# A change to a kernel

A Trainium2 kernel in raw Bass. Each change is traced through the code before it is run; then its result is given, and at the end why.

## The inputs

From the reference program:

~~~python
D_MODEL = 1024
BATCH = 1
SEQ = 1024
DEPTH = 1
DEC_BATCH = 8
DEC_SEQ = 1
PAST_LEN = 256
PAGE_SIZE = 128
HEAD_DIM = 64
DIL_PAIRS = ((128, 1), (512, 4), (2048, 16))
N_DIL = 3
H_G = D_MODEL // 256
N_A_HEADS = N_DIL * H_G
H_B = D_MODEL // 128
A_W = N_A_HEADS * HEAD_DIM
B_W = H_B * HEAD_DIM
N_IN = 3 * A_W + 3 * B_W + 2 * D_MODEL
BLK = 128
Q_BLK = 128
ALIBI_MAX = 8.0
SB_BIAS_INIT = -6.0
N_GROUPS = 4
E_PER = 8
N_EXPERTS = N_GROUPS * E_PER
TOP_K = 2
D_EXPERT = D_MODEL // 2
PLE_DIM = 256
EPS = 1e-6
kernel_name = 'dilated_stickbreak_hmoe_decoder_step'
_drawn_inputs = setup_inputs
def setup_inputs(seed: int = 0) -> dict:
    key = jax.random.key(seed)
    ks = iter(jax.random.split(key, 40))
    nrm = lambda shape, scale: jax.random.normal(next(ks), shape, jnp.float32) * scale
    gain = lambda shape: 1.0 + nrm(shape, 0.02)
    n_pages = PAST_LEN // PAGE_SIZE
    used = DEC_BATCH * n_pages
    n_pool = used + max(1, used // 4)
    page_table = jax.random.permutation(next(ks), n_pool)[:used].reshape(DEC_BATCH, n_pages).astype(jnp.int32)
    return {
        'x_prompt': nrm((BATCH, SEQ, D_MODEL), 1.0),
        'x_sample': nrm((DEC_BATCH, DEC_SEQ, D_MODEL), 1.0),
        'cache_win1': nrm((DEPTH, DEC_BATCH, min(DIL_PAIRS[0][0], PAST_LEN), 2, H_G, HEAD_DIM), 1.0),
        'cache_win2': nrm((DEPTH, DEC_BATCH, min(DIL_PAIRS[1][0], PAST_LEN), 2, H_G, HEAD_DIM), 1.0),
        'cache_win3': nrm((DEPTH, DEC_BATCH, min(DIL_PAIRS[2][0], PAST_LEN), 2, H_G, HEAD_DIM), 1.0),
        'cache_sb': nrm((DEPTH, n_pool, PAGE_SIZE, 2, H_B, HEAD_DIM), 1.0),
        'page_table': page_table,
        'p_prompt': nrm((DEPTH, BATCH, SEQ, PLE_DIM), 1.0),
        'p_sample': nrm((DEPTH, DEC_BATCH, DEC_SEQ, PLE_DIM), 1.0),
        'g_mix': gain((DEPTH, D_MODEL)),
        'w_in': nrm((DEPTH, D_MODEL, N_IN), D_MODEL ** -0.5),
        'w_oa': nrm((DEPTH, H_G * HEAD_DIM, D_MODEL), (H_G * HEAD_DIM) ** -0.5),
        'w_ob': nrm((DEPTH, B_W, D_MODEL), B_W ** -0.5),
        'b_sb': SB_BIAS_INIT + nrm((DEPTH, H_B), 0.5),
        'w_out': nrm((DEPTH, D_MODEL, D_MODEL), D_MODEL ** -0.5),
        'g_moe': gain((DEPTH, D_MODEL)),
        'w_rg': nrm((DEPTH, D_MODEL, N_GROUPS), D_MODEL ** -0.5),
        'b_rg': nrm((DEPTH, N_GROUPS), 0.01),
        'w_re': nrm((DEPTH, D_MODEL, N_GROUPS * E_PER), D_MODEL ** -0.5),
        'b_re': nrm((DEPTH, N_GROUPS * E_PER), 0.01),
        'w_up': nrm((DEPTH, N_EXPERTS, D_MODEL, D_EXPERT), D_MODEL ** -0.5),
        'w_gate': nrm((DEPTH, N_EXPERTS, D_MODEL, D_EXPERT), D_MODEL ** -0.5),
        'w_down': nrm((DEPTH, N_EXPERTS, D_EXPERT, D_MODEL), D_EXPERT ** -0.5),
        'g_ple': gain((DEPTH, D_MODEL)),
        'w_pg': nrm((DEPTH, D_MODEL, D_MODEL), D_MODEL ** -0.5),
        'w_pp': nrm((DEPTH, PLE_DIM, D_MODEL), PLE_DIM ** -0.5),
        'g_final': gain((D_MODEL,)),
    }
def setup_inputs(seed=0):
    import zlib
    import numpy as np
    out = dict(_drawn_inputs(seed))
    spreads = {}
    factors = {'g_mix': 2.838,
     'b_sb': 2.972,
     'b_rg': 24.183,
     'b_re': 13.815,
     'g_ple': 59.159,
     'g_final': 7.838,
     'cache_sb': 8.0,
     'g_moe': 3.97}
    for name, (base, spread) in spreads.items():
        noise = np.random.default_rng([zlib.crc32(name.encode()), seed]).standard_normal(out[name].shape)
        drawn = base * np.exp(spread * noise) if base else spread * noise
        out[name] = __import__('jax').numpy.asarray(drawn.astype(out[name].dtype))
    for name, factor in factors.items():
        out[name] = (out[name] * factor).astype(out[name].dtype)
    return out
~~~

## The kernel

This version passes the check below. Parts that the changes do not touch are left out, as marked.

~~~python
from contextlib import ExitStack
import concourse.bass as bass
from concourse import mybir
F32 = mybir.dt.float32
F32R = mybir.dt.float32r
I32 = mybir.dt.int32
ALU = mybir.AluOpType
ACT = mybir.ActivationFunctionType
AX = mybir.AxisListType.X
P = 128
D = 1024
KD = D // P
SEQ = 1024
DEC = 8
NT = SEQ + DEC
QT = SEQ // P
# ... lines 17 to 19 left out
DIL = ((128, 1), (512, 4), (2048, 16))
A_W = N_DIL * H_G * HD
B_W = H_B * HD
# ... lines 23 to 25 left out
CA, CB = A_W // P, B_W // P
NSPLIT = 3
NS = NT // NSPLIT
# ... lines 29 to 37 left out
ASG = 2 * NT
# ... lines 39 to 47 left out
def need(eng, sem, value):
    if not isinstance(value, int) or value > 0:
        eng.wait_ge(sem, value)
def looped(eng, n, step):
    step(0)
    with eng.Fori(1, n) as it:
        step(it)
# ... lines 55 to 59 left out
def rows(t):
    return P if t < QT else DEC
def products(pe, out, w_high, w_low, m_high, m_low, first, last):
    pe.matmul(out, w_low, m_high, start=first, stop=False)
    pe.matmul(out, w_high, m_low, start=False, stop=False)
    return pe.matmul(out, w_high, m_high, start=False, stop=last)
def norm_in(nc, g, x_of):
    ctx = ExitStack()
    with ctx:
        sb = lambda n, s, d=F32: ctx.enter_context(nc.sbuf_tensor(n, s, d))
        sem = lambda n: ctx.enter_context(nc.semaphore(n))
# ... lines 71 to 78 left out
        tp = [ctx.enter_context(nc.psum_tensor(f"n_tp{j}", [P, KD, P], F32)) for j in range(2)]
        x_in = [sem(f"n_x_in{j}") for j in range(R)]
        gm_in, ssq, mean, root, inv, scaled, turned, stored = map(sem, (
# ... lines 82 to 84 left out
        def _(sp):
            with nc.allow_non_contiguous_dma(reason="1024 gains, once"):
                sp.dma_start(gm[:, :], g["g_mix"].rearrange("a (k p) -> p (a k)", p=P)).then_inc(gm_in, 16)
            for t in range(TT):
                if t >= R:
                    sp.wait_ge(scaled, t - R + 1)
                sp.dma_start(xt[0:rows(t), t % R, :], x_of(t)).then_inc(x_in[t % R], 16)
        @block.scalar
        def _(act):
            for t in range(TT):
                r = rows(t)
# ... lines 96 to 103 left out
        def _(dve):
            dve.wait_ge(gm_in, 16)
            for t in range(TT + 1):
                if t < TT:
                    r = rows(t)
                    dve.wait_ge(ssq, t + 1)
                    dve.tensor_scalar(rt[0:r, t:t + 1], ss[0:r, t:t + 1], 1.0 / D, EPS, ALU.mult,
                                      ALU.add).then_inc(mean, 1)
                    dve.wait_ge(root, t + 1)
                    dve.reciprocal(rstd[0:r, t:t + 1], rt[0:r, t:t + 1]).then_inc(inv, 1)
                    dve.wait_ge(inv, t + 1)
                    if t >= 2:
                        dve.wait_ge(turned, t - 1)
                    dve.tensor_scalar(xn[0:r, t % 2, :], xt[0:r, t % R, :], rstd[0:r, t:t + 1], None,
                                      ALU.mult).then_inc(scaled, 1)
                if t >= 1:
                    u = t - 1
                    r = rows(u)
                    dve.wait_ge(turned, u + 1)
                    dve.tensor_tensor(g["u"][:, :, u * P:u * P + r], tp[u % 2][:, :, 0:r],
                                      gm[:, :].unsqueeze(2).to_broadcast([P, KD, r]),
                                      ALU.mult).then_inc(stored, 1)
        @block.tensor
        def _(pe):
            pe.wait_ge(g["ident_set"], 2)
            for t in range(TT):
                r = rows(t)
                pe.wait_ge(scaled, t + 1)
                if t >= 2:
                    pe.wait_ge(stored, t - 1)
                for k in range(KD):
                    last = pe.transpose(tp[t % 2][:, k, 0:r], xn[0:r, t % 2, k * P:(k + 1) * P],
                                        g["ident"][0:r, 0:r])
                last.then_inc(turned, 1)
        @block.gpsimd
        def _(pool):
            pool.memset(g["ident"][:, :], 0.0).then_inc(g["ident_set"], 1)
            pool.wait_ge(g["ident_set"], 1)
            pool.affine_select(out=g["ident"][:, :], in_=g["ident"][:, :], compare_op=ALU.not_equal, fill=1.0,
                               base=0, pattern=[[-1, P]], channel_multiplier=1).then_inc(g["ident_set"], 1)
def project(nc, g):
    ctx = ExitStack()
    with ctx:
        sb = lambda n, s, d=F32: ctx.enter_context(nc.sbuf_tensor(n, s, d))
        sem = lambda n: ctx.enter_context(nc.semaphore(n))
        w = sb("p_w", [P, 2, KD, P])
        wh = sb("p_wh", [P, 2, KD, P], F32R)
        wl = sb("p_wl", [P, 2, KD, P], F32R)
        zc = sb("p_zc", [P, 2, NT])
# ... lines 153 to 209 stand in the diff
                act.wait_ge(w_in[b], it * 16 + 16)
                need(act, acc_full, (it - 1) * 2 * NSPLIT + (b + 1) * NSPLIT)
                act.activation(wh[:, b, :, :], w[:, b, :, :], ACT.Copy).then_inc(wh_full, 1)
            cut(0, 0)
# ... lines 214 to 270 stand in the diff
    def unit(it, j, lag):
        p_, x = (it, j - lag) if j >= lag else (it - 1, j - lag + size)
        return p_, x // QT, x % QT, it * size + (j - lag)
    def there(it, j, lag):
        return not isinstance(it, int) or 0 <= it * size + j - lag < n * size
    def passes(eng, step, lag):
        for j in range(size):
            step(0, j)
        with eng.Fori(1, n) as it:
            for j in range(size):
                step(it, j)
        for j in range(lag):
            step(n, j)
    return unit, passes, there
def window_rows(g):
    ztok = g["ztok"]
    GW = H_G * HD
    jobs = [(f"win{x + 1}", min(DIL[x][0], SEQ), A_W + x * GW, 2 * A_W + x * GW, GW) for x in range(N_DIL)]
    jobs.append(("sb", SEQ, 3 * A_W + B_W, 3 * A_W + 2 * B_W, B_W))
    moves = []
    for name, m, kc, vc, width in jobs:
        for group, lo, hi in (("prompt", SEQ - m, SEQ), ("sample", SEQ, NT)):
            dst = g["out_" + name + "_" + group]
            for x, c in enumerate((kc, vc)):
                moves.append((dst[:, x, :], ztok[lo:hi, c:c + width]))
    return moves
def stick_and_gates(nc, g, c0):
    ctx = ExitStack()
    with ctx:
        sb = lambda n, s, d=F32: ctx.enter_context(nc.sbuf_tensor(n, s, d))
        sem = lambda n: ctx.enter_context(nc.semaphore(n))
        ps = lambda n, s: ctx.enter_context(nc.psum_tensor(n, s, F32))
        ORDER = (7, 0, 6, 1, 5, 2, 4, 3)
        PAIRS = H_B // 2
        STEPS = PAIRS * QT
        U = 2 * STEPS
        ZB, WB, HALF = 7, 3, 512
        FOLD, EXP, SCAN, RISE, TURN, VALUES, EVICT = 1, 2, 3, 4, 5, 6, 7
        LAST = U + EVICT
        CH = 2 * KD - c0
        M = KD * 3
        CHUNK = M * NSPLIT
        q = (g["opening"]["q"], g["opening"]["q1"])
# ... lines 314 to 317 left out
        z = sb("s_z", [P, ZB, SEQ])
        w = sb("s_w", [P, WB, SEQ])
        r = (g["opening"]["r0"], sb("s_r", [P, SEQ]))
        aT = sb("s_aT", [P, 2, SEQ])
# ... lines 322 to 325 left out
        S = ps("s_S", [P, 2, HALF])
        tp = [ps(f"s_tp{j}", [P, 512]) for j in range(2)]
        O = [ps(f"s_O{j}", [P, 512]) for j in range(2)]
        acc = [ps(f"s_g_acc{j}", [P, 512]) for j in range(2)]
        const, kept = sem("s_const"), sem("s_kept")
        s_full, z_full, masked, r_full, w_full, e_full, t_full, cum_full, al_full, a_full = map(sem, (
            "s_s_full", "s_z_full", "s_masked", "s_r_full", "s_w_full", "s_e_full", "s_t_full",
            "s_cum_full", "s_al_full", "s_a_full"))
        tp_full, tp_read, o_full, o_read = map(sem, ("s_tp_full", "s_tp_read", "s_o_full", "s_o_read"))
# ... lines 335 to 337 left out
        gwh_full, gwl_full, acc_full, gate_full = map(sem, ("s_wh_full", "s_wl_full", "s_acc_full", "s_gate_full"))
        ident, zT, ztok, obT, uh, ul, gT = (g[n] for n in ("ident", "zT", "ztok", "obT", "uh", "ul", "gT"))
        CQ, CK, COLV = 3 * CA, 3 * CA + CB, 3 * A_W + 2 * B_W
        ztv = ztok[0:SEQ, :].rearrange("(t p) n -> p t n", p=P)
        win_v = g["w_in"].rearrange("a (k p) n -> p (a k) n", p=P)
# ... lines 343 to 357 left out
        first, count, n_tp = {}, {}, 0
        for s in range(LAST + 1):
            if live(s, TURN):
                u = s - TURN
                first[u], count[u] = n_tp, len(turn_groups(unit(u)[2] + 1))
# ... lines 363 to 370 left out
        evict_at = [min(done_at((n + 1) * M) + (n >= 8), LAST) for n in range(CH * NSPLIT)]
# ... lines 372 to 374 left out
        def _(sp):
            def load(p_):
                b = p_ % 2
                need(sp, o_full, (p_ - 1) * QT)
                sp.dma_start(q[b][:, :], zT[CQ + p_, :, 0:SEQ]).then_inc(qkv_in[b], 16)
                sp.dma_start(k[b][:, :], zT[CK + p_, :, 0:SEQ]).then_inc(qkv_in[b], 16)
                sp.dma_start(v[b][:, :, :], ztv[:, :, COLV + p_ * P:COLV + (p_ + 1) * P]).then_inc(qkv_in[b], 16)
                sp.dma_start(bias[b][:, :], g["b_sb"][:, 2 * p_:2 * p_ + 2].broadcast_to([P, 2])).then_inc(qkv_in[b], 16)
            def load_gate(c):
                need(sp, gwl_full, c)
                sp.dma_start(gw[:, :, :], win_v[:, :, QKV + (c0 + c) * P:QKV + (c0 + c + 1) * P]).then_inc(gw_in, 16)
            load(1)
# ... lines 387 to 389 left out
            for s in range(LAST + 1):
                if s >= 3 and rows_out:
                    dst, src = rows_out.pop(0)
                    sp.dma_start(dst, src).then_inc(kept, 16)
# ... lines 394 to 396 left out
                if s >= VALUES and (s - VALUES) % (2 * QT) == 0 and 1 <= (s - VALUES) // (2 * QT) < PAIRS - 1:
                    load((s - VALUES) // (2 * QT) + 1)
                for c in range(CH):
                    if evict_at[c * NSPLIT + NSPLIT - 1] == s:
                        sp.wait_ge(gate_full, (c + 1) * NSPLIT)
# ... lines 402 to 404 left out
            sp.wait_ge(kept, n_kept)
        @block.tensor
        def _(pe):
# ... lines 408 to 417 left out
            def turn(u):
                pe.wait_ge(a_full, u + 1)
                for n, (t0, m) in enumerate(turn_groups(unit(u)[2] + 1)):
                    need(pe, tp_read, first[u] + n - 1)
                    for t in range(m):
                        last = pe.transpose(tp[(first[u] + n) % 2][:, t * P:(t + 1) * P],
                                            z[:, u % ZB, (t0 + t) * P:(t0 + t + 1) * P], ident[:, :])
                    last.then_inc(tp_full, 1)
            def values(st):
                p_, i = st // QT, ORDER[st % QT]
                u = 2 * st + 1
                pe.wait_ge(tp_read, first[u] + count[u])
# ... lines 430 to 436 left out
            def gates(m0, m1):
                for m in range(m0, m1):
                    grp, x = divmod(m, M)
                    c, s = divmod(grp, NSPLIT)
# ... lines 441 to 447 left out
                    last = pe.matmul(acc[grp % 2][:, 0:NS], lhs[:, c % 2, kk, :], rhs[:, kk, t], start=(x == 0),
                                     stop=(x == M - 1), skip_group_check=True)
                    if x == M - 1:
                        last.then_inc(acc_full, 1)
            for s in range(LAST + 1):
# ... lines 453 to 458 left out
                if live(s, TURN):
                    turn(s - TURN)
# ... lines 461 to 463 left out
        def _(act):
            act.preload_act_table_set("natural_log_exp_and_others")
            def cut(c):
                act.wait_ge(gw_in, 16 * (c + 1))
                need(act, acc_full, (c - 1) * NSPLIT)
                act.activation(gwh[:, c % 2, :, :], gw[:, :, :], ACT.Copy).then_inc(gwh_full, 1)
            def evict(grp):
                c, s = divmod(grp, NSPLIT)
                if s == 0:
                    need(act, g_out[c % 2], 16 * (c // 2))
                act.wait_ge(acc_full, grp + 1)
                act.activation(gate[:, c % 2, s * NS:(s + 1) * NS], acc[grp % 2][:, 0:NS], ACT.Copy).then_inc(gate_full, 1)
            for s in range(LAST + 1):
# ... lines 477 to 484 left out
                if s < U and piece(s // 2, s % 2) > 0:
                    st, c = divmod(s, 2)
                    n = piece(st, c)
                    for b in range(2):
                        u = 2 * st + b
                        act.wait_ge(s_full, z_first[st, c] + b + 1)
                        if c == 0 and u >= ZB:
                            act.wait_ge(tp_full, first[u - ZB] + count[u - ZB])
# ... lines 493 to 506 left out
                for grp in range(CH * NSPLIT):
# ... lines 508 to 517 left out
        def _(dve):
# ... lines 519 to 522 left out
            for s in range(LAST + 1):
# ... lines 524 to 556 left out
                if live(s, TURN):
                    u = s - TURN
                    need(dve, o_full, u // 2)
                    for n, (t0, m) in enumerate(turn_groups(unit(u)[2] + 1)):
                        dve.wait_ge(tp_full, first[u] + n + 1)
                        dve.tensor_copy(aT[:, u % 2, t0 * P:(t0 + m) * P],
                                        tp[(first[u] + n) % 2][:, 0:m * P]).then_inc(tp_read, 1)
def dilated(nc, g):
    ctx = ExitStack()
    with ctx:
        sb = lambda n, s, d=F32: ctx.enter_context(nc.sbuf_tensor("d_" + n, s, d))
        sem = lambda n: ctx.enter_context(nc.semaphore("d_" + n))
        ps = lambda n, s: ctx.enter_context(nc.psum_tensor("d_" + n, s, F32))
        PAIRS = H_G // 2
        STRIDE = DIL[1][1]
        UNITS = 2 * QT
        TOTAL = PAIRS * UNITS
# ... lines 574 to 600 left out
        at = lambda lag: {score_step(a) + lag: a for a in range(TOTAL)}
# ... lines 602 to 616 left out
        acc = sb("acc", [P, PAIRS, SEQ])
# ... lines 618 to 629 left out
        S = [[ps(f"S{n}{b}", [P, 512]) for b in range(2)] for n in range(2)]
        tp = [ps(f"tp{b}", [P, 512]) for b in range(2)]
# ... lines 632 to 636 left out
        drawn, kept, bias_step, bias_set = map(sem, ("drawn", "kept", "bias_step", "bias_set"))
        s_full, row_full, joint_step, nm_full, p_full, tp_full, o_full, oa_read, ob_read, fin = map(sem, (
            "s_full", "row_full", "joint_step", "nm_full", "p_full", "tp_full", "o_full", "oa_read",
            "ob_read", "fin"))
        nat_full, nat_kept, far_full, sum_full, total_step, inv_full, inv_kept = map(sem, (
# ... lines 642 to 649 left out
        ident, zT, ztok, oaT = g["ident"], g["zT"], g["ztok"], g["oaT"]
# ... lines 651 to 658 left out
        def load_qk(eng, p_, x):
            c = x * PAIRS + p_
            eng.dma_start(q[:, p_, x, :], zT[c, :, 0:SEQ]).then_inc(qk_in[p_][x], 16)
            eng.dma_start(k[:, p_, x, :], zT[CA + c, :, 0:SEQ]).then_inc(qk_in[p_][x], 16)
# ... lines 663 to 674 left out
        def _(sp):
# ... lines 676 to 681 left out
            def classes_out(p_, src, at, dst, out_sem, in_sem):
                for b in range(2):
                    sp.dma_start(classes(p_, at)[:, b, :, :], by_class(src, p_)[:, b, :, :]).then_inc(out_sem, 16)
                sp.wait_ge(out_sem, 32)
                sp.dma_start(dst, natural(p_, at)).then_inc(in_sem, 16)
            for x in range(N_DIL):
                load_qk(sp, 0, x)
            with nc.allow_non_contiguous_dma(reason="maxima and sums in another order"):
# ... lines 690 to 693 left out
                for p_ in range(PAIRS):
# ... lines 695 to 699 left out
                    for b in range(2):
                        sp.dma_start(inv[b * HD:(b + 1) * HD, p_, :],
                                     maxes[p_, 3, b, :].unsqueeze(0).broadcast_to([HD, SEQ])).then_inc(n_in[p_][1], 16)
        @block.gpsimd
        def _(pool):
            pool.iota(dist[:, :], pattern=[[-1, BAND]], base=P, channel_multiplier=1).then_inc(drawn, 1)
            pool.wait_ge(bias_step, 3)
            for x in range(N_DIL):
                pool.affine_select(out=md[:, x, :], in_=md[:, x, :], compare_op=ALU.is_ge, fill=NEG, base=P,
                                   pattern=[[-1, BAND]], channel_multiplier=1).then_inc(kept, 1)
            for x in range(2):
                pool.wait_ge(kept, x + 1)
                pool.affine_select(out=md[:, x, :], in_=md[:, x, :], compare_op=ALU.is_ge, fill=NEG,
                                   base=REACH[x] - P, pattern=[[1, BAND]], channel_multiplier=-1).then_inc(kept, 1)
        @block.tensor
        def _(pe):
# ... lines 716 to 729 left out
            def turn(a):
                p_, u = place(a)
                for b in range(2):
                    pe.wait_ge(p_full, 2 * a + b + 1)
                    need(pe, pT_full[b], a)
                    for t in range(width(u) // P):
                        c = START[u] + t * P
                        last = pe.transpose(tp[b][:, t * P:(t + 1) * P], row[:, b, c:c + P], ident[:, :])
                    last.then_inc(tp_full, 1)
# ... lines 739 to 773 left out
            def natural_rows(p_):
                pe.wait_ge(row_full, 2 * (p_ * UNITS + QT))
                pe.transpose(nat_ps, mst[:, p_, 0, :, :], ident[:, :]).then_inc(nat_full, 1)
            def far_maxima(p_):
                pe.wait_ge(m_in[p_][1], 16)
                pe.transpose(far_ps, mrows[:, p_, 1, :], ident[0:ROWS, 0:ROWS]).then_inc(far_full, 1)
            def far_sums(p_):
                pe.wait_ge(n_in[p_][0], 16)
                pe.transpose(sum_ps, drows[:, p_, 0, :], ident[0:ROWS, 0:ROWS]).then_inc(sum_full, 1)
            def inverse_rows(p_):
                pe.wait_ge(total_step, 2 * (p_ + 1))
                pe.transpose(inv_ps, total[:, p_, :, :], ident[:, :]).then_inc(inv_full, 1)
# ... lines 786 to 805 left out
        def _(act):
# ... lines 807 to 811 left out
            for s in range(LAST):
                if s in at_evict and place(at_evict[s])[1] < QT:
# ... lines 814 to 816 left out
                    act.activation(acc[:, p_, queries(u)], O[a % 2][:, 0:P], ACT.Copy).then_inc(oa_read, 1)
                if s in at_turn:
# ... lines 819 to 821 left out
                    act.wait_ge(tp_full, 2 * a + 2)
                    act.activation(pT[:, a % 2, 1, 0:n], tp[1][:, 0:n], ACT.Copy).then_inc(pT_full[1], 1)
# ... lines 824 to 832 left out
        def _(dve):
# ... lines 834 to 844 left out
            dve.wait_ge(kept, 5)
# ... lines 846 to 850 left out
            for s in range(LAST):
# ... lines 852 to 861 left out
                if s in at_turn:
# ... lines 863 to 865 left out
                    dve.wait_ge(tp_full, 2 * a + 1)
                    dve.tensor_copy(pT[:, a % 2, 0, 0:n], tp[0][:, 0:n]).then_inc(pT_full[0], 1)
                if s in at_score:
                    a = at_score[s]
                    p_, u = place(a)
                    for b in range(2):
                        dve.wait_ge(s_full, 2 * a + b + 1)
                        if p_:
                            dve.wait_ge(tp_full, 2 * (a - UNITS) + b + 1)
# ... lines 875 to 906 left out
                if s in at_done:
# ... lines 908 to 910 left out
                    dve.tensor_tensor(oaT[:, p_, 0:SEQ], acc[:, p_, :], inv[:, p_, :], ALU.mult).then_inc(fin, 1)
def decode_and_gates(nc, g, chunks):
    ctx = ExitStack()
    with ctx:
        sb = lambda n, s, d=F32: ctx.enter_context(nc.sbuf_tensor(n, s, d))
        sem = lambda n: ctx.enter_context(nc.semaphore(n))
        ps = lambda n, s: ctx.enter_context(nc.psum_tensor(n, s, F32))
# ... lines 918 to 923 left out
        GROUPS = chunks * NSPLIT
# ... lines 925 to 961 left out
        acc = [ps(f"g_acc{j}", [P, 512]) for j in range(3)]
# ... lines 963 to 968 left out
        cleared, kq_in, v_in, pool_step, bias_set, dve_step, scored, s_full, sT_full, row_full, p_full, pn_full, \
            pT_full, pT_read, oT_full, done = map(sem, (
# ... lines 971 to 973 left out
        table_in, ev_in, eq_in, ebias_in, multiplied, es_full, esT_full, z_full, w_full, t_full, \
            al_full, a_full, aT_full, aT_read, eoT_full = map(sem, (
# ... lines 976 to 978 left out
        ek_in = [sem(f"e_k_in{b}") for b in range(DEC)]
        gw_in = [sem(f"g_w_in{j}") for j in range(2)]
        g_out = [sem(f"g_g_out{j}") for j in range(2)]
        gwh_full, gwl_full, acc_full, gate_full = map(sem, ("g_wh_full", "g_wl_full", "g_acc_full", "g_gate_full"))
        pages = g["cache_sb"].rearrange("a n k c h d -> (a n) k c (h d)")
        n_pool = pages.shape[0]
        ident, ztok, oaT, obT, uh, ul, gT = (g[n] for n in ("ident", "ztok", "oaT", "obT", "uh", "ul", "gT"))
        win_v = g["w_in"].rearrange("a (k p) n -> p (a k) n", p=P)
        tok = ztok[SEQ:NT, :]
        block = ctx.enter_context(nc.Block())
        def cached(eng, dst, cache_at, x, done_sem):
            p0, n, step = ((0, P, 1), (0, N1, DIL[1][1]), (N1, N2, DIL[2][1]))[x]
            c = g[f"cache_win{x + 1}"]
            src = c[0, :, 0:n * step:step, cache_at, :, :].rearrange("b n h d -> n b (h d)")
            eng.dma_start(dst[p0:p0 + n, min(x, 1), :, :], src).then_inc(done_sem, 16)
        def own_row(eng, dst, own_at, x, done_sem):
# ... lines 995 to 997 left out
        def _(sp):
            def query(x):
                p0, n = ((0, P), (0, N1), (N1, N2))[x]
                q = tok[:, x * GW:(x + 1) * GW].unsqueeze(0)
                sp.dma_start(Q[p0:p0 + n, min(x, 1), :, :], q.broadcast_to([n, DEC, GW])).then_inc(kq_in, 16)
            def load_page(dst, b, x, at, done_sem):
# ... lines 1004 to 1034 left out
            sp.wait_ge(es_full, DEC * PG)
            sp.dma_start(o["q"][:, :], g["zT"][3 * CA, :, 0:SEQ]).then_inc(o["qkv_in"][0], 16)
# ... lines 1037 to 1269 left out
def merge(nc, g):
    ctx = ExitStack()
    with ctx:
        sb = lambda n, s, d=F32: ctx.enter_context(nc.sbuf_tensor(n, s, d))
        sem = lambda n: ctx.enter_context(nc.semaphore(n))
        KA, KB = 2, CB
        KO = KA + KB
        PASSES = KD // 2
# ... lines 1278 to 1286 left out
        bank = [[ctx.enter_context(nc.psum_tensor(f"m_{n}{j}", [P, 512], F32)) for n in ("ya", "yb")]
                for j in range(3)]
        w_in = [sem(f"m_w_in{j}") for j in range(2)]
        g_in = [sem(f"m_g_in{j}") for j in range(2)]
        full, wh_full, wl_full, oh_full, ol_full, sig_full, part_full, merged, mh_full, ml_full = map(sem, (
# ... lines 1292 to 1299 left out
        def _(sp):
            def load(it, b):
                f = it * 2 + b
                need(sp, wl_full, (it - 1) * 2 + b + 1)
                for lo, hi, t in ((0, KA, "w_oa"), (KA, KO, "w_ob")):
                    sp.dma_start(w[:, b, lo:hi, :], kp(t)[:, :, bass.ds(f * P, P)]).then_inc(w_in[b], 16)
                need(sp, part_full, ((it - 1) * U + (b + 1) * NSPLIT) * 2)
                for x in range(2):
                    sp.dma_start(gate[:, b, x, :], gT[bass.ds(f + x * KD, 1), :, :]
                                 .rearrange("a p n -> (a p) n")).then_inc(g_in[b], 16)
# ... lines 1310 to 1315 left out
        def _(pe):
            def step(it):
                for b in range(2):
                    pe.wait_ge(wl_full, it * 2 + b + 1)
                    for s in range(NSPLIT):
                        j = b * NSPLIT + s
                        need(pe, part_full, it * (2 * U) + (2 * j - 4))
                        t = slice(s * NS, (s + 1) * NS)
                        for k in range(KO):
                            if isinstance(it, int) and j == 0:
                                pe.wait_ge(ol_full, k + 1)
                            last = products(pe, bank[j % 3][k >= KA][:, 0:NS], wh[:, b, k, :], wl[:, b, k, :],
                                            oh[:, k, t], ol[:, k, t], k in (0, KA), k in (KA - 1, KO - 1))
                        last.then_inc(full, 1)
# ... lines 1330 to 1358 left out
        def _(dve):
# ... lines 1360 to 1367 left out
            def step(it, more=True):
                for b in range(2):
                    dve.wait_ge(sig_full, it * 2 + b + 1)
                    for s in range(NSPLIT):
                        j = b * NSPLIT + s
                        dve.wait_ge(full, it * U + j + 1)
                        need(dve, merged, it * U + (j - 1))
                        for x in range(2):
                            dve.tensor_tensor(part[:, j % 2, x, :], gate[:, b, x, s * NS:(s + 1) * NS],
                                              bank[j % 3][x][:, 0:NS], ALU.mult).then_inc(part_full, 1)
                    if more:
                        cut(it + 1, b)
                    for s in range(NSPLIT):
                        j = b * NSPLIT + s
                        dve.wait_ge(mh_full, it * U + (j + 1))
                        dve.tensor_tensor(place(mTl, it, b, s), summed[:, j, :], place(mTh, it, b, s), ALU.subtract)\
                            .then_inc(ml_full, 1)
# ... lines 1385 to 1387 left out
        def _(pool):
            def step(it):
                for j in range(U):
                    pool.wait_ge(part_full, it * (2 * U) + (2 * j + 2))
                    need(pool, ml_full, (it - 1) * U + (j + 1))
                    pool.tensor_tensor(summed[:, j, :], part[:, j % 2, 0, :], part[:, j % 2, 1, :],
                                       ALU.add).then_inc(merged, 1)
            looped(pool, PASSES, step)
def residual(nc, g, x_of):
    ctx = ExitStack()
    with ctx:
        sb = lambda n, s, d=F32: ctx.enter_context(nc.sbuf_tensor(n, s, d))
        sem = lambda n: ctx.enter_context(nc.semaphore(n))
        ps = lambda n, s: ctx.enter_context(nc.psum_tensor(n, s, F32))
        RING = 4
# ... lines 1403 to 1413 left out
        acc = [ps(f"r_acc{j}", [P, D]) for j in range(2)]
        tp = ps("r_tp", [P, KD, P])
        lg = ps("r_lg", [P, 64])
        w_in = [sem(f"r_w_in{j}") for j in range(RING)]
        wh_full, wl_full = sem("r_wh_full"), sem("r_wl_full")
        x_in = [sem(f"r_x_in{j}") for j in range(2)]
        small_in, acc_full, h_full, ssq, mean, root, inv, u2_full, tp_full, u2T_full, lg_full, lg_read, cleared = \
            map(sem, ("r_small_in", "r_acc_full", "r_h_full", "r_ssq", "r_mean", "r_root", "r_inv", "r_u2_full",
                      "r_tp_full", "r_u2T_full", "r_lg_full", "r_lg_read", "r_cleared"))
        u2, logit, mTh, mTl, ident = g["u2"], g["logit"], g["mTh"], g["mTl"], g["ident"]
# ... lines 1424 to 1527 left out
def route(nc, g):
    ctx = ExitStack()
    with ctx:
        sb = lambda n, s, d=F32: ctx.enter_context(nc.sbuf_tensor("t_" + n, s, d))
        sem = lambda n: ctx.enter_context(nc.semaphore("t_" + n))
# ... lines 1533 to 1536 left out
        el, a32, oh1, oh2, both, pos = (sb(n, T32) for n in ("el", "a32", "oh1", "oh2", "both", "pos"))
# ... lines 1538 to 1718 left out
def experts(nc, g):
    ctx = ExitStack()
    with ctx:
        sb = lambda n, s, d=F32: ctx.enter_context(nc.sbuf_tensor("x_" + n, s, d))
        sem = lambda n: ctx.enter_context(nc.semaphore("x_" + n))
        ps = lambda n, s: ctx.enter_context(nc.psum_tensor("x_" + n, s, F32))
# ... lines 1725 to 1738 left out
        gh_full, uh_full, gl_full, ul_full, x_clear = (g["x_" + n] for n in ("gh_full", "uh_full", "gl_full", "ul_full", "x_clear"))
# ... lines 1740 to 1746 left out
        xs, ys, meta_row, ident, from_token, to_row = (g[n] for n in ("xs", "ys", "meta_row", "ident", "from_token", "to_row"))
# ... lines 1748 to 1768 left out
        def _(sp):
            def step(it, b):
                n = it * 2 + b
                col = n * 4
                e = sp.value_load(meta_row[0:1, bass.ds(col, 1)], min_val=0, max_val=NE - 1)
                w = lambda W: W[bass.ds(e, 1), :, :, :].rearrange("a p k f -> (a p) k f")
                opening = isinstance(it, int) and n == 0
                for dst, src, cut, done in () if opening else ((wg, Wg, gl_full, wg_in), (wu, Wu, ul_full, wu_in)):
                    for half in range(2):
                        need(sp, cut, it * 4 + (2 * b - 1 + half))
                        sp.dma_start(dst[:, HALVES[half], :], w(src)[:, HALVES[half], :]).then_inc(done[half], 16)
                one = lag(it, b, 1)
                if one:
                    load_down(*one)
# ... lines 1783 to 1797 left out
        def _(pe):
            def turn(new, b, it):
                pe.wait_ge(x_in[b], it * 16 + 16)
                by_k = x[:, b, :].rearrange("t (p k) -> t k p", k=KD)
                need(pe, xl_full, new)
                for k in range(KD):
                    last = pe.transpose(tpx[:, k, :], by_k[:, k, :], ident[:, :])
                last.then_inc(tpx_full, 1)
# ... lines 1806 to 1836 left out
            def step(it, j):
                one, two = lag(it, j, 1), lag(it, j, 2)
                if one:
                    gate(one[0])
                if two:
                    turn_hidden(two[0])
                if one:
                    up(one[0])
                turn(it * 2 + j, j, it)
                if two:
                    down(*two)
# ... lines 1848 to 1857 left out
        def _(act):
# ... lines 1859 to 1880 left out
            def step(it, j):
                one, two, three = lag(it, j, 1), lag(it, j, 2), lag(it, j, 3)
                new = it * 2 + j
                if three:
                    output(*three)
                if two:
                    high_down(*two)
                if one:
                    sigmoid(one[0])
                if two:
                    high_hidden(two[0])
                opening = isinstance(it, int) and new == 0
                if not opening:
                    high(new, wg, wgh, wg_in, g_full, gh_full)
                act.wait_ge(tpx_full, new + 1)
                need(act, u_full, new)
                act.activation(xh[:, :, :], tpx[:, :, :], ACT.Copy).then_inc(xh_full, 1)
                if not opening:
                    high(new, wu, wuh, wu_in, u_full, uh_full)
# ... lines 1900 to 1913 left out
        def _(dve):
# ... lines 1915 to 1939 left out
            def step(it, j):
                one, two = lag(it, j, 1), lag(it, j, 2)
                new = it * 2 + j
                if two:
                    low_down(two[0], two[1])
                if one:
                    gated(one[0])
                if two:
                    hidden_T(two[0])
                for half in range(2):
                    low(new, half, wg, wgh, wgl, gh_full, gl_full)
                if one:
                    hidden(one[0])
                low_x(new)
                for half in range(2):
                    low(new, half, wu, wuh, wul, uh_full, ul_full)
# ... lines 1956 to 1969 left out
        def _(pool):
# ... lines 1971 to 1988 left out
            def step(it, j):
                gather(it * 2 + j, j, it)
                four = lag(it, j, 4)
                if four:
                    scatter(*four)
# ... lines 1994 to 1999 left out
def finish(nc, g, p_of, y_of):
    ctx = ExitStack()
    with ctx:
        sb = lambda n, s, d=F32: ctx.enter_context(nc.sbuf_tensor("f_" + n, s, d))
        sem = lambda n: ctx.enter_context(nc.semaphore("f_" + n))
        ps = lambda n, s: ctx.enter_context(nc.psum_tensor("f_" + n, s, F32))
# ... lines 2006 to 2022 left out
        tp = ps("tp", [P, KD, P])
# ... lines 2024 to 2035 left out
        wt, ys, ident = (g[n] for n in ("wt", "ys", "ident"))
# ... lines 2037 to 2229 left out
def build(nc, g):
    ctx = ExitStack()
    with ctx:
        def dram(n, s, d=F32):
            return nc.dram_tensor(n, s, d, kind="Internal").ap()
        def sb(n, s, d=F32):
            return ctx.enter_context(nc.sbuf_tensor(n, s, d))
        weights = ExitStack()
        def held(n, s, d=F32):
            return weights.enter_context(nc.sbuf_tensor(n, s, d))
# ... lines 2240 to 2242 left out
        g["gT"] = nc.dram_tensor("gT", (2 * KD, P, NT), F32, kind="Internal").ap()
        g["xs"] = nc.dram_tensor("xs", (NT, D), F32, kind="Internal").ap()
        g["ys"] = nc.dram_tensor("ys", (ASG, D), F32, kind="Internal").ap()
# ... lines 2246 to 2248 left out
        g["ident"] = sb("ident", [P, P])
# ... lines 2250 to 2252 left out
        opening = {"qkv_in": [ctx.enter_context(nc.semaphore(f"s_qkv_in{j}")) for j in range(2)],
                   "gw_in": ctx.enter_context(nc.semaphore("s_g_w_in"))}
# ... lines 2255 to 2265 left out
        uh = nc.sbuf_tensor("uh", [P, KD, NT], F32R, side="right")
        g["uh"] = uh.__enter__()
        ul = nc.sbuf_tensor("ul", [P, KD, NT], F32R, side="right")
        g["ul"] = ul.__enter__()
        with nc.sbuf_tensor("u2", [P, TT, D], F32) as u2:
# ... lines 2271 to 2276 left out
            first = nc.free_semaphores[0]
# ... lines 2278 to 2301 left out
            for n in ("wg_in", "wu_in"):
                g["x_" + n] = [ctx.enter_context(nc.semaphore(f"x_{n}{j}")) for j in range(2)]
            for n in ("gh_full", "uh_full", "gl_full", "ul_full", "x_clear"):
                g["x_" + n] = ctx.enter_context(nc.semaphore("x_" + n))
# ... lines 2306 to 2335 left out
~~~

## The check

Each version is built for the chip and then run in the instruction-level simulator with its race detector on. The run must end, and the outputs must be finite and agree with the reference within bounds. A version can fail by a data race, a semaphore race, a deadlock, NaN or inf, wrong values, a read of memory that it has not written, or a refusal by the build. The simulator fills memory that was never written with NaN and refuses most reads of bytes that still belong to an earlier tile.

## Change 1, to the kernel above

~~~diff
--- before.py
+++ after.py
@@ -153,57 +153,74 @@
         zk = sb("p_zk", [P, 2, TT, P])
         acc = [ctx.enter_context(nc.psum_tensor(f"p_acc{j}", [P, 512], F32)) for j in range(6)]
         tp = [ctx.enter_context(nc.psum_tensor(f"p_tp{j}", [P, 4, P], F32)) for j in range(2)]
+        tail = [acc[b * NSPLIT][0:DEC, 512 - P:512] for b in range(2)]
         w_in = [sem(f"p_w_in{j}") for j in range(2)]
         z_out = [sem(f"p_z_out{j}") for j in range(2)]
         k_out = g["pool_dma"][0:2]
-        acc_full, zc_full, tp_full, zk_full, wh_full, wl_full, uh_full, ul_full = map(sem, (
-            "p_acc_full", "p_zc_full", "p_tp_full", "p_zk_full", "p_wh_full", "p_wl_full", "p_uh_full", "p_ul_full"))
+        acc_full, zc_full, tail_full, tail_read, tp_full, zk_full, wh_full, wl_full, uh_full, ul_full = map(sem, (
+            "p_acc_full", "p_zc_full", "p_tail_full", "p_tail_read", "p_tp_full", "p_zk_full", "p_wh_full", "p_wl_full",
+            "p_uh_full", "p_ul_full"))
         u, uh, ul, ident, zT, ztok = g["u"], g["uh"], g["ul"], g["ident"], g["zT"], g["ztok"]
         win_v = g["w_in"].rearrange("a (k p) n -> p (a k) n", p=P)
         zt_v = ztok[0:SEQ, :].rearrange("(t p) n -> p t n", p=P)
         block = ctx.enter_context(nc.Block())
         PASSES = CHUNKS // 2
-        GROUPS = [(0, 4), (4, 4), (8, 1)]
-        NG_ = len(GROUPS)
+        KEPT = CA + CB
+        GROUPS = [(0, 4), (4, 4)]
+        RUNS = [(0, CA, CA, True), (CA, KEPT, 3 * CA + CB - 2 * CA, True),
+                (KEPT, KEPT + CA // 2, -2 * KEPT, False),
+                (KEPT + CA // 2, PASSES, 3 * CA - 2 * (KEPT + CA // 2), False)]
+        def each_pass(eng, step):
+            for lo, hi, shift, kept in RUNS:
+                step(lo, shift, kept)
+                inner = hi - (hi == PASSES)
+                if inner > lo + 1:
+                    with eng.Fori(lo + 1, inner) as it:
+                        step(it, shift, kept)
+                if hi == PASSES:
+                    step(PASSES - 1, shift, kept)
+        def first(it):
+            return isinstance(it, int) and it == 0
+        def final(it):
+            return isinstance(it, int) and it == PASSES - 1
+        def kept_before(it):
+            return isinstance(it, int) and it <= KEPT
         @block.sync
         def _(sp):
-            def load(it, b):
-                sp.dma_start(w[:, b, :, :], win_v[:, :, bass.ds((it * 2 + b) * P, P)]).then_inc(w_in[b], 16)
-            load(0, 0)
-            load(0, 1)
-            with sp.Fori(0, PASSES - 1) as it:
+            def step(it, shift, kept):
                 for b in range(2):
-                    sp.wait_ge(wl_full, it * 2 + b + 1)
-                    load(it + 1, b)
+                    need(sp, wl_full, it * 2 + (b - 1))
+                    sp.dma_start(w[:, b, :, :], win_v[:, :, bass.ds((it * 2 + (b + shift)) * P, P)]).then_inc(w_in[b], 16)
+            each_pass(sp, step)
         @block.tensor
         def _(pe):
-            def turn(it, b):
+            def turn(it, b, kept):
                 pe.wait_ge(zc_full, it * 2 * NSPLIT + (b + 1) * NSPLIT)
-                for n, (t0, m) in enumerate(GROUPS):
-                    j = b * NG_ + n
-                    need(pe, zk_full, it * 2 * NG_ + (j - 1))
+                for n, (t0, m) in enumerate(GROUPS if kept else ()):
+                    need(pe, zk_full, it * 4 + (2 * b + n - 1))
                     for t in range(t0, t0 + m):
-                        last = pe.transpose(tp[j % 2][0:rows(t), t - t0, :],
-                                            zc[:, b, t * P:t * P + rows(t)], ident[:, :])
+                        last = pe.transpose(tp[n][:, t - t0, :], zc[:, b, t * P:(t + 1) * P], ident[:, :])
                     last.then_inc(tp_full, 1)
-            def step(it):
+                need(pe, tail_read, it * 2 + (b - 1))
+                pe.transpose(tail[b], zc[:, b, SEQ:NT], ident[:, :]).then_inc(tail_full, 1)
+            def step(it, shift, kept):
                 for b in range(2):
                     need(pe, zc_full, (it - 1) * 2 * NSPLIT + (b + 1) * NSPLIT)
-                    pe.wait_ge(wl_full, it * 2 + b + 1)
+                    pe.wait_ge(wl_full, it * 2 + (b + 1))
                     for s in range(NSPLIT):
                         t = slice(s * NS, (s + 1) * NS)
                         for k in range(KD):
-                            if isinstance(it, int) and b == 0 and s == 0:
+                            if first(it) and b == 0 and s == 0:
                                 pe.wait_ge(ul_full, k + 1)
                             last = products(pe, acc[b * NSPLIT + s][:, 0:NS], wh[:, b, k, :], wl[:, b, k, :],
                                             uh[:, k, t], ul[:, k, t], k == 0, k == KD - 1)
                         last.then_inc(acc_full, 1)
                     if b == 1:
-                        turn(it, 0)
-                    elif not isinstance(it, int):
-                        turn(it - 1, 1)
-            looped(pe, PASSES, step)
-            turn(PASSES - 1, 1)
+                        turn(it, 0, kept)
+                    elif not first(it):
+                        turn(it - 1, 1, kept or kept_before(it))
+            each_pass(pe, step)
+            turn(PASSES - 1, 1, False)
         @block.scalar
         def _(act):
             def cut(it, b):
@@ -214,57 +231,60 @@
             for k in range(KD):
                 act.activation(uh[:, k, :], u[:, k, :], ACT.Copy).then_inc(uh_full, 1)
             cut(0, 1)
-            def step(it, more=True):
+            def step(it, shift, kept):
                 for b in range(2):
-                    need(act, tp_full, it * 2 * NG_ + (b - 1) * NG_)
+                    need(act, tail_full, it * 2 + (b - 1))
                     need(act, z_out[b], it * 16)
                     for s in range(NSPLIT):
-                        act.wait_ge(acc_full, it * 2 * NSPLIT + b * NSPLIT + s + 1)
+                        act.wait_ge(acc_full, it * 2 * NSPLIT + (b * NSPLIT + s + 1))
                         act.activation(zc[:, b, s * NS:(s + 1) * NS], acc[b * NSPLIT + s][:, 0:NS],
                                        ACT.Copy).then_inc(zc_full, 1)
-                    if more:
+                    if not final(it):
                         cut(it + 1, b)
                 for b in range(2):
                     act.wait_ge(zc_full, it * 2 * NSPLIT + (b + 1) * NSPLIT)
-                    act.dma_start(zT[bass.ds(it * 2 + b, 1), :, :].rearrange("a p n -> (a p) n"),
+                    act.dma_start(zT[bass.ds(it * 2 + (b + shift), 1), :, :].rearrange("a p n -> (a p) n"),
                                   zc[:, b, :]).then_inc(z_out[b], 16)
-            looped(act, PASSES - 1, step)
-            step(PASSES - 1, more=False)
+            each_pass(act, step)
             for b in range(2):
                 act.wait_ge(z_out[b], PASSES * 16)
         @block.vector
         def _(dve):
             def cut(it, b):
-                dve.wait_ge(wh_full, it * 2 + b + 1)
+                dve.wait_ge(wh_full, it * 2 + (b + 1))
                 dve.tensor_tensor(wl[:, b, :, :], w[:, b, :, :], wh[:, b, :, :], ALU.subtract).then_inc(wl_full, 1)
             cut(0, 0)
             for k in range(KD):
                 dve.wait_ge(uh_full, k + 1)
                 dve.tensor_tensor(ul[:, k, :], u[:, k, :], uh[:, k, :], ALU.subtract).then_inc(ul_full, 1)
             cut(0, 1)
-            def step(it, more=True):
+            def step(it, shift, kept):
                 for b in range(2):
-                    if more:
+                    if not final(it):
                         cut(it + 1, b)
-                    need(dve, k_out[b], it * 32)
-                    for n, (t0, m) in enumerate(GROUPS):
-                        j = b * NG_ + n
-                        dve.wait_ge(tp_full, it * 2 * NG_ + j + 1)
-                        r = rows(t0)
-                        dve.tensor_copy(zk[0:r, b, t0:t0 + m, :], tp[j % 2][0:r, 0:m, :]).then_inc(zk_full, 1)
-            looped(dve, PASSES - 1, step)
-            step(PASSES - 1, more=False)
+                    if kept or kept_before(it):
+                        need(dve, k_out[b], it * 32)
+                    else:
+                        dve.wait_ge(k_out[b], it * 16 + KEPT * 16)
+                    for n, (t0, m) in enumerate(GROUPS if kept else ()):
+                        dve.wait_ge(tp_full, it * 4 + (2 * b + n + 1))
+                        dve.tensor_copy(zk[:, b, t0:t0 + m, :], tp[n][:, :, :]).then_inc(zk_full, 1)
+                    dve.wait_ge(tail_full, it * 2 + (b + 1))
+                    dve.tensor_copy(zk[0:DEC, b, QT, :], tail[b]).then_inc(tail_read, 1)
+            each_pass(dve, step)
         @block.gpsimd
         def _(pool):
-            def step(it):
+            def step(it, shift, kept):
                 for b in range(2):
-                    c = it * 2 + b
-                    pool.wait_ge(zk_full, it * 2 * NG_ + (b + 1) * NG_)
-                    pool.dma_start(zt_v[:, :, bass.ds(c * P, P)], zk[:, b, 0:QT, :]).then_inc(k_out[b], 16)
-                    pool.dma_start(ztok[SEQ:NT, bass.ds(c * P, P)], zk[0:DEC, b, QT, :]).then_inc(k_out[b], 16)
-            looped(pool, PASSES, step)
+                    at = bass.ds((it * 2 + (b + shift)) * P, P)
+                    if kept:
+                        pool.wait_ge(zk_full, it * 4 + 2 * (b + 1))
+                        pool.dma_start(zt_v[:, :, at], zk[:, b, 0:QT, :]).then_inc(k_out[b], 16)
+                    pool.wait_ge(tail_read, it * 2 + (b + 1))
+                    pool.dma_start(ztok[SEQ:NT, at], zk[0:DEC, b, QT, :]).then_inc(k_out[b], 16)
+            each_pass(pool, step)
             for b in range(2):
-                pool.wait_ge(k_out[b], PASSES * 32)
+                pool.wait_ge(k_out[b], (PASSES + KEPT) * 16)
 def turn_groups(n):
     return [(a, min(4, n - a)) for a in range(0, n, 4)]
 def pipeline(n, size):
~~~

### Trace

1. The hunks in order.
 - `tail[b]` is a view of `acc[b * NSPLIT][0:DEC, 384:512]`, so it lies in the banks of acc[0] and acc[3]. `tail_full` and `tail_read` are new semaphores.
 - `GROUPS` loses (8, 1). `RUNS`, `each_pass`, `first`, `final` and `kept_before` are new.
 - sync: loads are permuted by `shift`, with a wait on `wl_full`.
 - tensor: `turn` writes tp[n] only if kept, then tail[b]. Its waits are on `zk_full` and `tail_read`.
 - scalar: the zc reuse wait moves from `tp_full` to `tail_full`, and the zT index is shifted.
 - vector: the `k_out` count changes, zk groups are copied from tp[n], and the tail is copied to zk row QT.
 - gpsimd: the prompt DMA is issued only for kept passes, and the sample DMA waits on `tail_read`. The final count becomes (PASSES + KEPT) * 16.

2. Coverage of chunks. A_W is 768 and B_W is 512, so CA = 6, CB = 4, there are 30 chunks, PASSES = 15 and KEPT = 10. The runs are (0,6,+6), (6,10,+10), (10,13,-20) and (13,15,-8). They give chunks 6..17, 22..29, 0..5 and 18..21, each once. `each_pass` runs step(0), Fori 1..5, step(6), Fori 7..9, step(10), Fori 11..12, step(13), then inner = 14, which is not above 14, and step(14). That makes fifteen trips. In the Fori at it = 11, b = 0, the chunk is 22 - 20 = 2, so no address goes negative.

3. Are the skipped prompt rows of ztok read? The unkept chunks are the q columns 0..767 and 2304..2815. `window_rows` takes columns from A_W up and from 3*A_W + B_W up, which are k and v. `ztv` is read from COLV = 3328. The q of the sample comes from rows SEQ:NT, which are still written. The printed readers are covered.

4. Weight buffers. The load for (it, b) waits for `wl_full` 2it + b - 1, which is the cut of (it-1, b). For it = 1, b = 0 that is 1; for it = 14, b = 1 it is 28. The subtraction follows the read by ScalarE through `wh_full`, so both readers of w are done.

5. tp and zk counts. For (it, b, n), tp[n] was last read by copy number 4it + 2b + n - 1. At it = 0, b = 1, n = 0 the wait is 1, which is right. VectorE waits for `tp_full` 4it + 2b + n + 1: 1, 2, 3, 4 in pass 0, and 40 at it = 9, b = 1, n = 1. In step(10) tensor calls `turn(9, 1, False or True)`, so the last kept turn still makes its two groups. At it = 11 the argument is False. gpsimd waits for `zk_full` 4it + 2(b+1), at most 40. These agree.

6. `k_out`. Each kept pass adds 32 per b and each later pass adds 16. Before pass 10 the wait is 320, before pass 11 it is 176 + 160 = 336, and before pass 14 it is 384. The end is 25 * 16 = 400 = 320 + 80. All increments of a pass are required before zk is overwritten, and the next pass's DMAs wait behind those overwrites. Whether later users of `pool_dma` expect an absolute base stands in left-out lines.

7. zc reuse. ScalarE waits for `tail_full` 2it + b - 1 before it writes zc of (it, b). That is the tail transpose of (it-1, b), the last one issued in that turn, and the Trainium skill (TensorE: Matmul & The Clock Gate) says matmuls complete in program order. The older transposes have read zc by then. This closes.

8. Deadlock question: VectorE in step(it), b = 1 waits for `tail_full` 2it + 2, made by tensor in step(it+1) after its b = 0 matmuls. Those need `wl_full` 2it + 3, from `cut(it + 1, 0)` at the head of VectorE's step(it). It is already given. At it = 14 the closing `turn(14, 1, False)` supplies tail_full 30. No cycle appears.

9. Operands of the tail transpose: input [128, 8] and ident [128, 128] give [8, 128] fp32, 512 bytes inside bank columns 384..511. The matmuls use columns 0..343. No bytes overlap, and the PSUM total stays at 6 + 2 = 8 banks. A later `start=True` clears only written bits, and the transposed data stays.

10. Who else touches that bank while the tail is in use? Writing it: `turn(it, 0)` first waits for `zc_full` 6it + 3, so ScalarE has finished reading acc[0]. That side is ordered.

11. Reading it: VectorE runs `dve.wait_ge(tail_full, it * 2 + (b + 1))` and then `tensor_copy(zk[0:DEC, b, QT, :], tail[b])`. After `turn(0, 0)` tensor goes to step(1), b = 0. Its waits are `need(pe, zc_full, 3)`, already met by the turn, and `wl_full` >= 3. The third `wl_full` comes from `cut(1, 0)`, which VectorE issues at the start of step(0), before the copy of tail[0]. Neither wait names `tail_read`, nor any count made after that copy. The only wait on `tail_read` in tensor is in `turn`, and the one guarding tail[0] again comes after those matmuls.

12. So in pass 1 the matmuls into `acc[0][:, 0:344]` start right behind the tail transpose, just when `tail_full` releases VectorE to read acc[0] at partitions 0..7. Both are in bank 0, quadrant 0. The page PSUM — Partial Sum Buffer of the Trainium skill says a TensorE write and a VectorE read on one bank and quadrant collide even at disjoint columns, and asks for a guard per bank and quadrant. The guard is missing.

13. The b = 1 side is the same. `turn(it - 1, 1)` is followed by the matmuls of (it, 1) into acc[3], gated by `wl_full` 2it + 2, whose cut precedes the copy of tail[1]. In a middle pass, it = 7, the wait of 16 is made in step(6) before that read. It recurs on every trip with a successor.

14. A second pair: ScalarE evicts acc[0] of pass it+1 after `tail_full` and `acc_full`, not `tail_read`. VectorE's tail read is therefore unordered with it as well. A full matmul group normally lies between, so this pair is less likely to overlap.

15. Did the old code hide such a pair? Its sample transpose went to tp[j % 2], a bank that no matmul group used, and `zk_full` guarded its reuse. The exposure is new.

16. Weighing: indices, counts, liveness and bytes all close. What remains is the PSUM bank shared between running matmuls and VectorE's tail read, first met in pass 1 and unordered by any wait. The forecast is a bank conflict reported as a data race. The doubt is whether the detector judges by bank or only by bytes, since the bytes are disjoint and would give right values.

Verdict before the run: it fails with a data race (chance of passing: 34 in 100).

### Result

The version failed with a data race.

~~~text
PsumBankConflict: PSUM bank conflict (core 0): DVE READ(p_acc0) and the earlier PE WRITE(p_acc0) both use PSUM bank 0, partitions 0-31, and nothing orders them: the earlier instruction is PE instruction #244 and engine DVE is only synchronized with PE instructions through #225.
Prior Instruction I-615 :  PE Matmult out=[dt.float32@p_acc0_set:[[512, 128], [1, 344]]] in=[dt.float32r@uh_set+6192:[[8256, 128], [1, 344]], dt.float32r@p_wl_set+768:[[2048, 128], [1, 128]]] start_tensor_calc=False stop_tensor_calc=False tile_size=(128, 128) tile_position=(0, 0) 
Current Instruction I-2214 : DVE TensorCopy wait:S[p_tail_full]>=1 out=[dt.float32@p_zk_set+1024:[[2304, 8], [1, 128]]] in=[dt.float32@p_acc0_set+384:[[512, 8], [1, 128]]]  update:S[p_tail_read]++1
~~~

## Trying a fix

Step 11 found it: DVE's `tensor_copy` from `tail[0]` reads p_acc0 in bank 0, partitions 0-31, unordered with PE #244, a `p_acc0` matmul of pass 1. The matmuls of (it, b) need `tail_read` 2it + b - 1 first; this also closes step 13.

~~~diff
--- before.py
+++ after.py
@@ -207,4 +207,5 @@
                 for b in range(2):
                     need(pe, zc_full, (it - 1) * 2 * NSPLIT + (b + 1) * NSPLIT)
+                    need(pe, tail_read, it * 2 + (b - 1))
                     pe.wait_ge(wl_full, it * 2 + (b + 1))
                     for s in range(NSPLIT):
~~~

The wait puts each tail read before the next matmuls in its bank, and through `acc_full` before ScalarE's next eviction. Its copies depend only on turns, cuts and stores that precede those matmuls, so no cycle appears; at it = 0 `need` drops it. The remaining risk is the smaller final `k_out` count, since later users of `pool_dma` stand in left-out lines. Chance of passing: 86 in 100.

The patched version passed the check.

The pass bears out the missing `tail_read` order; it was not run on a chip. The wait cures the fault without extra order: the matmuls of (it, b) open with the group that uses the tail's bank. They can no longer overlap the last copy of `tail[b]`. The `tail_read` wait in `turn` is now implied, 28 before `turn(14, 1, False)` included, and could go. The forecast's `pool_dma` risk, on left-out lines, did not appear.

## Why change 1 failed

The rule that decides is in the PSUM page of the Trainium skill: a guard must cover bank and 32-partition quadrant, not bytes. Before the change the sample transpose went to tp[j % 2], which no matmul group uses, and `zk_full` held its reuse; ScalarE alone read the accumulators.

By the same page a chip can be harmed as well: a TensorE write and a VectorE read that overlap in time collide even at disjoint columns, ending with error 1004 and mostly wrong read data (not run).

The trace in hindsight. Steps 11 and 12 decided it and hold. The recounts of steps 5 and 6 agree: `k_out` 320 + 80 = 400, `zk_full` 40 at it = 9.

The failing run settles step 16's doubt: the checker judges by bank and partitions 0-31, not bytes. Step 13's pair on acc[3] and step 14's ScalarE eviction were not reported. The patched version has neither, since its matmuls wait for the last tail read in their bank and the eviction waits for those matmuls. Step 6 left the base of `pool_dma` to left-out lines; the patched version keeps the new count and passes.

To carry over. When a small result is placed in the unused columns of a matmul accumulator's bank, check that the next matmul group into that bank and quadrant is ordered after the small result's reader, and that any other engine's access there is ordered with it too. Disjoint columns in one bank and quadrant give no protection between two engines.
